# A change to a kernel

A Trainium2 kernel in Tile. Each change is traced through the code before it is run; then its result is given, and at the end why.

## The inputs

From the reference program:

~~~python
D_MODEL = 1024
BATCH = 1
SEQ = 512
DEPTH = 1
MEM_LEN = 256
ML_HEADS = 4
ML_DQK = 64
ML_DV = 128
ML_CONV = 4
ML_CHUNK = 64
ML_W = ML_HEADS * ML_DV
ML_QK_W = 2 * ML_HEADS * ML_DQK
RW_HEADS = 8
RW_DH = 64
RW_W = RW_HEADS * RW_DH
RW_DECAY_LORA = 64
RW_AAA_LORA = 64
RW_GATE_LORA = 128
RW_IN_W = 3 * RW_W + RW_DECAY_LORA + RW_AAA_LORA + RW_GATE_LORA
RW_SIZES = (RW_W, RW_W, RW_W, RW_DECAY_LORA, RW_AAA_LORA, RW_GATE_LORA)
RW_GN_EPS = 64e-5
CA_HEADS = 4
CA_DH = 128
CA_W = CA_HEADS * CA_DH
N_BRANCH = 3
IN_SIZES = (ML_QK_W, ML_W, ML_W, ML_HEADS, ML_HEADS, RW_IN_W, CA_W, N_BRANCH * D_MODEL)
D_IN = sum(IN_SIZES)
N_EXPERTS = 32
TOP_K = 4
D_FF = 1024
SWIGLU_LIMIT = 7.0
SWIGLU_ALPHA = 1.702
MOE_BLOCK = 128
DN_ALPHA = (2 * DEPTH) ** 0.25
DN_BETA = (8 * DEPTH) ** -0.25
LN_EPS = 1e-5
kernel_name = 'hybrid_mlstm_rwkv7_xattn_moe_deepnorm'
~~~

The reference program's inputs, by name, type and shape:

~~~text
x: float32 [1, 512, 1024]
mem: float32 [1, 256, 1024]
ln_in_g: float32 [1024]
ln_in_b: float32 [1024]
mem_ln_g: float32 [1024]
mem_ln_b: float32 [1024]
w_in: float32 [1, 1024, 6920]
ml_conv_w: float32 [1, 4, 512]
ml_conv_b: float32 [1, 512]
ml_ig_b: float32 [1, 4]
ml_fg_b: float32 [1, 4]
ml_norm_g: float32 [1, 512]
rw_mu: float32 [1, 1792]
rw_w0: float32 [1, 512]
rw_w_up: float32 [1, 64, 512]
rw_a0: float32 [1, 512]
rw_a_up: float32 [1, 64, 512]
rw_g_up: float32 [1, 128, 512]
rw_kk: float32 [1, 512]
rw_ka: float32 [1, 512]
rw_rk: float32 [1, 8, 64]
rw_ln_g: float32 [1, 512]
rw_ln_b: float32 [1, 512]
ca_w_kv: float32 [1, 1024, 1024]
gate_b: float32 [1, 3072]
w_br_ml: float32 [1, 512, 1024]
w_br_rw: float32 [1, 512, 1024]
w_br_ca: float32 [1, 512, 1024]
w_o: float32 [1, 1024, 1024]
ln1_g: float32 [1, 1024]
ln1_b: float32 [1, 1024]
router_w: float32 [1, 1024, 32]
router_b: float32 [1, 32]
w_gu: float32 [1, 32, 1024, 2048]
b_gu: float32 [1, 32, 2048]
w_dn: float32 [1, 32, 1024, 1024]
b_dn: float32 [1, 32, 1024]
ln2_g: float32 [1, 1024]
ln2_b: float32 [1, 1024]
~~~

## The kernel

This version passes the check below. Parts that the changes do not touch are left out, as marked.

~~~python
from contextlib import ExitStack
import numpy as np
import concourse.bass as bass
import concourse.bacc as bacc
import concourse.tile as tile
from concourse import mybir
from concourse._compat import with_exitstack
from concourse.bass_utils import run_bass_kernel_spmd
from concourse.masks import make_identity
F32 = mybir.dt.float32
F32R = mybir.dt.float32r
I32 = mybir.dt.int32
# ... lines 13 to 18 left out
DS = bass.ds
D = 1024
S = 512
M = 256
NE = 32
DFF = 1024
P = 128
# ... lines 26 to 41 left out
MANUAL = dict(engines={mybir.EngineType.PE})
# ... lines 43 to 46 left out
def kernel_fn(ctx, tc, A, out, dbg=None, upto=99):
    nc = tc.nc
    V, G, SC, PE = nc.vector, nc.gpsimd, nc.scalar, nc.tensor
# ... lines 50 to 53 left out
    wr = wrs.enter_context(tc.tile_pool(name="wr", bufs=1, side="right"))
# ... lines 55 to 63 left out
    def act(o, i, f, bias=0.0, scale=1.0, **kw):
        return SC.activation(o, i, f, bias=bias, scale=scale, **kw)
    def split(H, L, src):
        act(H, src, AF.Copy)
        V.tensor_tensor(L, src, H.bitcast(F32), op=OP.subtract)
    def mm3(ps, l, r, start, stop):
        PE.matmul(ps, l[1], r[0], start=start, stop=False)
        PE.matmul(ps, l[0], r[0], start=False, stop=False)
        PE.matmul(ps, l[0], r[1], start=False, stop=stop)
# ... lines 73 to 85 left out
    min_ = [ld.tile([P, D], F32, name="min", tag="xin", bufs=6) for _ in range(2)]
    xin = [ld.tile([P, D], F32, name="xin", tag="xin", bufs=6) for _ in range(4)]
# ... lines 88 to 91 left out
    G.memset(ones, 1.0)
    mhalf = const.tile([P, 16], F32, name="mhalf")
    G.memset(mhalf, -0.5)
    ident = const.tile([P, P], F32, name="ident")
    make_identity(nc, ident)
    def rsq(o, var, eps, n):
        G.tensor_scalar(o, var, eps, None, op0=OP.add)
        G.tensor_tensor(o, o, mhalf[:, 0:n], op=OP.pow)
# ... lines 100 to 109 left out
        V.tensor_scalar(dst, src, s[0], s[1], op0=OP.subtract, op1=OP.mult)
# ... lines 111 to 114 left out
    G.iota(idx_pm, pattern=[[1, P]], base=0, channel_multiplier=-1, allow_small_or_imprecise_dtypes=True)
    pcol = const.tile([P, 1], F32, name="pcol")
    G.iota(pcol, pattern=[[0, 1]], base=0, channel_multiplier=1, allow_small_or_imprecise_dtypes=True)
    frow = const.tile([P, P], F32, name="frow")
    G.iota(frow, pattern=[[1, P]], base=0, channel_multiplier=0, allow_small_or_imprecise_dtypes=True)
    def pv(name, i=0, n=1):
        return par[:, POFF[name] + i:POFF[name] + i + n]
    class Order:
# ... lines 123 to 125 left out
        def spawn(self, *gens):
            for g in gens:
                self.live.append([g, self.now])
# ... lines 129 to 134 left out
        def prep(self, i):
            while self.prepped <= i and self.prepped < len(self.units):
# ... lines 137 to 164 left out
                if self.due(x[1]):
                    try:
                        w = next(x[0])
                        x[1] = self.now + w if isinstance(w, (int, float)) else w
                    except StopIteration:
                        self.live.remove(x)
                    return True
            return False
        def run(self, until=None, drain=False):
            while (self.live if not (until or drain) else
                   drain and (self.live or self.pos < len(self.units)) or until and until not in self.done):
                if self.step() or self.stream():
                    continue
                t = [x[1] for x in self.live if isinstance(x[1], (int, float))]
                t += [self.done[x[1]] + 1.0 for x in self.live if isinstance(x[1], str) and x[1] in self.done]
                assert t, ("stuck", [x[1] for x in self.live], self.pos)
                self.now = max(self.now, min(t))
    S_ = Order()
    def bcast(t, ap):
        n = ap.shape[-1]
        nc.gpsimd.dma_start(t, bass.AP(tensor=ap.tensor, offset=ap.offset, ap=[[0, P], [1, n]]))
        return t
    spawn, run, done = S_.spawn, S_.run, S_.done
    def mm(o, l, r, start=True, stop=True):
        S_.cost(o, l, r)
        PE.matmul(o, l, r, start=start, stop=stop)
    def tr(o, i, idn):
        S_.cost(o, i, idn)
        PE.transpose(o, i, idn)
    def m3(ps, l, r, start, stop):
        mm(ps, l[1], r[0], start, False)
        mm(ps, l[0], r[0], False, False)
        mm(ps, l[0], r[1], False, stop)
    yes = lambda: True
    def unit(name, src, c0, x, evac, n=S, ready=yes, K=D):
        kt = K // P
        w = 1024 // kt
        def load():
            raw = wr.tile([P, kt, w], F32, name="wraw", tag="wraw", bufs=WB)
            nc.sync.dma_start(raw, src[:, c0:c0 + w].rearrange("(k p) c -> p k c", p=P))
            return raw
        def prep():
            raw = early.pop(name, None)
            raw = load() if raw is None else raw
            H = wr.tile([P, kt, w], F32R, name="wH", tag="wH", bufs=2)
            L = wr.tile([P, kt, w], F32R, name="wL", tag="wL", bufs=2)
            split(H, L, raw)
            return H, L
        def go(u):
            H, L = u["w"]
            xx = x()
            for q in range(0, w, P):
                ps = mmps()
                for k in range(kt):
                    m3(ps[:, 0:n], (H[:, k, q:q + P], L[:, k, q:q + P]),
                       (xx[0][:, k, :], xx[1][:, k, :]), k == 0, k == kt - 1)
                    if k % 2 and k < kt - 1:
                        yield 1
                g = evac(ps[:, 0:n], q // P)
                if g is not None:
                    spawn(g)
                if q + P < w:
                    yield 1
        S_.units.append(dict(name=name, prep=prep, run=go, ready=ready, load=load))
# ... lines 229 to 235 stand in the diff
    qk_d, v_d, og_d = keep("qk_d", (4, S)), keep("v_d", (4, 4, P)), keep("og_d", (4, S))
    gt_d, hc_d = keep("gt_d", (8, S)), keep("hc_d", (4, S))
    mr_d, bs_d = (dram.tile([n, S], F32, name=f"rows{n}") for n in (4, 8))
    def spt(name="spt"):
        return sp.tile([P, S], F32, name=name, tag="sp", bufs=5)
    def spill(dst, t):
        nc.gpsimd.dma_start(dst, t)
    xnT = (xnp.tile([P, 8, S], F32R, name="xnH"), xnp.tile([P, 8, S], F32R, name="xnL"))
    mnT = (mnp.tile([P, 8, M], F32R, name="mnH"), mnp.tile([P, 8, M], F32R, name="mnL"))
    xa_d = dram.tile([S, D], F32, name="xa_d")
    def ln_T(tiles, dst, g, b, k):
        n = len(tiles) * P
        tp = tps()
        for i, t in enumerate(tiles):
            tr(tp[:, i * P:(i + 1) * P], t[:, k * P:(k + 1) * P], ident)
        f = ld.tile([P, 512], F32, name="xf", tag="xf", bufs=3)
        act(f[:, 0:n], tp[:, 0:n], AF.Identity, bias=pv(b, k), scale=pv(g, k))
        act(dst[0][:, k, :], f[:, 0:n], AF.Copy)
        V.tensor_tensor(dst[1][:, k, :], f[:, 0:n], dst[0][:, k, :].bitcast(F32), op=OP.subtract)
    ommu = const.tile([P, 14], F32, name="ommu")
    omka = const.tile([P, 4], F32, name="omka")
    hsel = sp.tile([P, 4, 8], F32, name="hsel")
    before = const.tile([P, P], F32, name="before")
    cum = sp.tile([P, P], F32, name="cum")
    scmask = sp.tile([P, P], F32, name="scmask")
    id64 = sp.tile([P, 64], F32, name="id64")
    def consts_a():
        tp = tps()
        tr(tp[:, 0:32], pin[0], ident[0:32, 0:32])
        act(par[:, 0:32], tp[:, 0:32], AF.Copy)
    def consts_b():
        tp = tps()
        tr(tp[:, 0:NPAR - 32], pin[1], ident[0:NPAR - 32, 0:NPAR - 32])
        act(par[:, 32:NPAR], tp[:, 0:NPAR - 32], AF.Copy)
        V.tensor_scalar(ommu, pv("rw_mu", 0, 14), -1.0, 1.0, op0=OP.mult, op1=OP.add)
        V.tensor_scalar(omka, pv("rw_ka", 0, 4), -1.0, 1.0, op0=OP.mult, op1=OP.add)
        V.tensor_scalar(before, idx_pm, 0.0, None, op0=OP.is_gt)
        V.tensor_scalar(cum, idx_pm, 0.0, None, op0=OP.is_ge)
        pmod = const.tile([P, 1], F32, name="pmod")
        V.tensor_scalar(pmod, pcol, 64.0, -64.0, op0=OP.is_ge, op1=OP.mult)
        V.tensor_tensor(pmod, pmod, pcol, op=OP.add)
        V.tensor_scalar(scmask[:, 0:64], frow[:, 0:64], pmod, None, op0=OP.is_gt)
        V.tensor_scalar(scmask[:, 64:128], frow[:, 0:64], pmod, None, op0=OP.is_ge)
        V.tensor_scalar(id64, frow[:, 0:64], pmod, None, op0=OP.is_equal)
        pdiv = const.tile([P, 1], F32, name="pdiv")
        V.tensor_scalar(pdiv, pcol, 64.0, None, op0=OP.is_ge)
        for j in range(4):
            V.tensor_scalar(hsel[:, j, :], frow[:, 0:8], -2.0 * j, pdiv, op0=OP.add, op1=OP.is_equal)
    flags = {}
    def ln_x():
        yield LX[0]
        s = []
        for i, t in enumerate(xin):
            mu, rs = ln_stats(t, ld)
            nm = ld.tile([P, 1], F32, name="nm", tag="nm", bufs=4)
            G.tensor_scalar(nm, mu, rs, -1.0, op0=OP.mult, op1=OP.mult)
            s.append((t, rs, nm))
            yield LX[1]
            if i:
                t, rs, nm = s[i - 1]
                act(t, t, AF.Identity, bias=nm, scale=rs)
                yield LX[2]
        t, rs, nm = s[3]
        act(t, t, AF.Identity, bias=nm, scale=rs)
        yield LX[3]
        for k in range(8):
            ln_T(xin, xnT, "ln_in_g", "ln_in_b", k)
            if k == 0:
                gB, bB = (bcast(ld.tile([P, D], F32, name=n, tag="xin", bufs=6), a)
# ... lines 305 to 308 left out
        for i in (2, 0, 3, 1):
            e = V if i < 2 else G
# ... lines 311 to 316 left out
    def ev_km(j):
        def ev(ps, _):
            t = spt()
            act(t[:, 0:M], ps, AF.Copy)
            spill(km_d[:, j, :], t[:, 0:M])
        return ev
    def ev_vm(j):
        def ev(ps, _):
            t = spt()
            act(t[:, 0:M], ps, AF.Copy)
            def post():
# ... lines 328 to 332 left out
                act(u[:, 0:M], tp[:, 0:M], AF.Copy)
# ... lines 334 to 349 left out
    for k in range(8):
# ... lines 351 to 353 left out
        if k == 3:
            S_.prep(1)
            params(nc.sync, [n for n, _ in PARAMS if n not in first])
    spawn(ln_x())
    run()
    run(until="vm3")
# ... lines 360 to 376 left out
    G.memset(fgb, 0.0)
# ... lines 378 to 380 left out
    G.memset(ZT, 0.0)
# ... lines 382 to 387 left out
    def tmp(n, bufs=2):
# ... lines 389 to 391 left out
    for i in range(2):
        G.memset(shs[i][:, 0:1], 0.0)
        G.memset(ws[i][:, :, 0:1], 0.0)
    def shift(dst, ps, j):
        sh = shs[j % 2]
        act(sh[:, 1:], ps, AF.Copy, scale=pv("rw_mu", j))
        V.scalar_tensor_tensor(dst, ps, ommu[:, j:j + 1], sh[:, 0:S], op0=OP.mult, op1=OP.add)
    def ev_wdad(ps, _):
        shift(wdad, ps, 12)
        act(wdad[0:64, :], wdad[0:64, :], AF.Tanh)
    def ev_gd(ps, _):
# ... lines 403 to 408 left out
    G.memset(oneh, 0.0)
    G.memset(oneh[:, :, 0:1], 1.0)
    ops_ = {}
    def ev_rk(n, j):
        def ev(ps, _):
# ... lines 414 to 417 left out
    def ev_vr(j):
        return lambda ps, _: shift(vF[:, j, :], ps, 8 + j)
# ... lines 420 to 426 left out
    def front(j):
# ... lines 428 to 430 left out
        act(sq, k, AF.Square, scale=pv("rw_kk", j))
        ps = tps()
        mm(ps, lr[64:128, j * P:(j + 1) * P], wdad[64:128, :])
        act(a, ps, AF.Sigmoid, bias=pv("rw_a0", j))
        ps = tps()
# ... lines 436 to 443 left out
        act(w[:, :, 1:65], w[:, :, 1:65], AF.Exp, scale=-EH)
        act(rin, rin, AF.Ln)
        act(rin, rin, AF.Exp, scale=-0.5)
# ... lines 447 to 460 left out
        V.tensor_tensor(kn, kn, a, op=OP.mult)
# ... lines 462 to 465 left out
        V.tensor_tensor(k, k, a, op=OP.mult)
# ... lines 467 to 471 left out
        for pb in range(2):
# ... lines 473 to 478 left out
            act(AT[:, :, 2 * j + pb, :], tp[:, 0:256].rearrange("p (i t) -> p i t", i=4), AF.Copy)
# ... lines 480 to 482 left out
        if j == 0:
            act(bs, bps[0:8, :], AF.Copy)
# ... lines 485 to 489 left out
    def ev_plain(dst, j, f, **kw):
        def ev(ps, _):
# ... lines 492 to 495 left out
    def ev_conv(j):
        def ev(ps, _):
            xp = sp.tile([P, S + 3], F32, name="xp", tag="xp")
            G.memset(xp[:, 0:3], 0.0)
            act(xp[:, 3:], ps, AF.Copy)
# ... lines 501 to 509 left out
    def ev_v(h):
        def ev(ps, _):
            t = spt()
            act(t, ps, AF.Copy)
            def post():
# ... lines 515 to 519 left out
                act(u, tp, AF.Copy)
# ... lines 521 to 525 left out
    def gate_prep():
        wg = wr.tile([P, 8, P], F32, name="wg", tag="wraw", bufs=WB)[:, :, 0:8]
# ... lines 528 to 532 left out
        for a, b in ((0, 0), (32, 4)):
            split(wgH[:, :, a:a + 4], wgL[:, :, a:a + 4], wg[:, :, b:b + 4])
# ... lines 535 to 537 left out
        ps = mmps()
# ... lines 539 to 545 left out
    def ml_gates(gr):
# ... lines 547 to 551 left out
        act(tg.rearrange("p a b -> p (a b)"), tp[:, 0:144], AF.Copy)
# ... lines 553 to 557 left out
        act(y, ab, AF.Exp, scale=-1.0)
        V.tensor_scalar(den, y, 2.0, None, op0=OP.add)
        V.reciprocal(den, den)
        V.tensor_tensor(z, y, den, op=OP.mult)
        V.tensor_tensor(z2, z, z, op=OP.mult)
# ... lines 563 to 567 left out
        V.tensor_tensor(sr, sr, z, op=OP.mult)
        V.scalar_tensor_tensor(lf, f, 0.0, sr, op0=OP.min, op1=OP.subtract)
# ... lines 570 to 577 left out
        V.tensor_tensor(at_, ig, Bt, op=OP.subtract)
# ... lines 579 to 588 left out
        act(em, em, AF.Exp, scale=-1.0)
# ... lines 590 to 592 left out
    for j in range(4):
        unit(f"cq{j}", w_in, C_CA + j * P, X_, ev_plain(qc_d, j, AF.Copy))
    S_.units.append(dict(name="ifg", prep=gate_prep, run=gate_run, ready=yes))
# ... lines 596 to 602 left out
    def gate_units(b, js):
        def ev(j):
            def f(ps, _):
# ... lines 606 to 612 left out
        for j in js:
            unit(f"gt{b}{j}", w_in, C_GATE + b * D + j * P, X_, ev(j), ready=yes if b == 2 else has("lt"))
    def branch(b, w, q):
        def ev(ps, jj):
            j = 2 * q + jj
            g = gts.pop((b, j), None)
# ... lines 619 to 633 left out
    def heads():
# ... lines 635 to 638 left out
        act(hselT.rearrange("a b c -> a (b c)"), tp[0:8, :], AF.Copy)
# ... lines 640 to 647 left out
    def inverse():
# ... lines 649 to 680 left out
        for cp in range(2):
            lo, hi = 64 * cp, 64 * cp + 32
            for b in range(2):
# ... lines 684 to 687 left out
                act(Y[hi:hi + 32, 16 * b:16 * b + 16, :], ps[hi:hi + 32, :].rearrange("p (a b) -> p a b", a=16), AF.Copy)
                yield IY
        for cp in range(2):
            lo, hi = 64 * cp, 64 * cp + 32
            for b in range(2):
# ... lines 693 to 696 left out
                act(ZT[lo:lo + 32, 16 * b:16 * b + 16, 32:64], ps[lo:lo + 32, :].rearrange("p (a b) -> p a b", a=16),
                    AF.Copy, scale=-1.0)
# ... lines 699 to 705 left out
    def ca_scores(hd, ps):
        for i in range(4):
# ... lines 708 to 714 left out
            act(p, s[:, 0:M], AF.Exp, bias=mx, scale=csc, accum_out=sm)
            V.reciprocal(sm, sm)
            V.tensor_scalar(p, p, sm, None, op0=OP.mult)
            ps.append(p)
            yield CY
    def ca_out(hd, ps):
        pT = cap.tile([P, 2, S], F32, name="pT", tag="pT", bufs=2)
        for m in range(2):
# ... lines 723 to 725 left out
            act(pT[:, m, :], tp, AF.Copy)
# ... lines 727 to 731 left out
        act(f, o, AF.Copy)
# ... lines 733 to 759 left out
    def operands():
        for c in range(8):
# ... lines 762 to 777 left out
            if cp == 0:
# ... lines 779 to 782 left out
                act(PB[:, :, 0:64], t2.rearrange("p (h t) -> p h t", h=8), AF.Copy)
# ... lines 784 to 786 left out
                UVs = [qp.tile([P, 8, 64], F32, name="UV", tag="UV", bufs=4) for _ in range(2)]
                for q in range(2):
                    act(UVs[q][64 * q:64 * q + 64, :, :], t3[64 * q:64 * q + 64, :].rearrange("p (h t) -> p h t", h=8), AF.Copy)
# ... lines 790 to 795 left out
            act(QKt, t1, AF.Copy)
# ... lines 797 to 799 left out
            act(PB[t0:t0 + 64, :, 64:128], bv[t0:t0 + 64, :].rearrange("p (h t) -> p h t", h=8), AF.Copy)
            yield 1.0
            Wn = qp.tile([P, 8, 64], F32, name="Wn", tag="Wn", bufs=2)
            for b in range(2):
# ... lines 804 to 808 left out
                act(Wn[u0:u0 + 64, 4 * b:4 * b + 4, :], w3[:, :, 0:64], AF.Copy, scale=-1.0)
# ... lines 810 to 827 left out
    def normed(i, ops):
        on = qp.tile([P, 8, 64], F32, name="on", tag="on", bufs=2)
        for pb in range(2):
            act(on[:, pb:8:2, :], ops[pb][:, 0:256].rearrange("p (j v) -> p j v", j=4), AF.Copy)
# ... lines 832 to 841 left out
        V.tensor_tensor(on, on, rs.unsqueeze(2).to_broadcast([P, 8, 64]), op=OP.mult)
# ... lines 843 to 846 left out
        act(oT[:, :, i * P:(i + 1) * P], tp.rearrange("p (j t) -> p j t", j=4), AF.Copy)
        prog["on"] = i + 1
        yield 1.0
    def states():
        St = None
        for c in range(8):
# ... lines 853 to 856 left out
            SM, UV, QKt, RT, MT = ch.pop(c)
            if c < 7:
# ... lines 859 to 866 left out
                act(Sn.rearrange("p j v -> p (j v)"), sn[:, 0:256], AF.Copy)
            if cp == 0:
                ops = [psum.tile([P, 512], F32, name="ops", tag="o", bufs=2) for _ in range(2)]
# ... lines 870 to 890 left out
    def gated():
        h = htile()
        for j in range(4):
# ... lines 894 to 897 left out
            split(h[0][:, j, :], h[1][:, j, :], oT[:, j, :])
# ... lines 899 to 923 left out
    G.memset(info.bitcast(F32), 0.0)
# ... lines 925 to 929 left out
    x1_d = dram.tile([S + 1, D], F32, name="x1_d")
    acc_d = dram.tile([S + 1 + P, D], F32, name="acc_d")
    def load(b, src):
        h, ts = htile(), []
        for j in range(4):
            ts.append(spt())
            nc.gpsimd.dma_start(ts[j], src[:, j, :])
        yield HY
        for j in range(4):
            split(h[0][:, j, :], h[1][:, j, :], ts[j])
# ... lines 940 to 949 left out
    def ml_weights(hd, W):
# ... lines 951 to 953 left out
        for i in range(4):
# ... lines 955 to 959 left out
            act(e[:, t0:], e[:, t0:], AF.Exp, scale=-1.0)
            w0 = woff[i] + t0
            V.tensor_tensor(W[:, w0:woff[i] + S], e[:, t0:], kq[:, t0:], op=OP.mult)
            G.affine_select(W[:, w0:w0 + P], W[:, w0:w0 + P], pattern=[[1, P]], compare_op=OP.is_ge,
                            fill=0.0, base=0, channel_multiplier=-1)
            yield 0.7
    def ml_out(hd, W, hn):
# ... lines 967 to 969 left out
        of = mq.tile([P, 4, P], F32, name="of", tag="of", bufs=1)
        for t in range(4):
# ... lines 972 to 974 left out
            act(of[:, t, :], o[:, 0:128], AF.Copy)
# ... lines 976 to 990 left out
    def ml_end(hd, hn, h):
# ... lines 992 to 996 left out
        split(h[0][:, hd, :], h[1][:, hd, :], f)
        yield 0.5
    def ml():
# ... lines 1000 to 1008 left out
        for n in range(6):
# ... lines 1010 to 1012 left out
            if 0 <= n - 1 < 4:
                hns[n - 1] = mq.tile([P, 4, P], F32, name="hn", tag="hn", bufs=2)
                yield from ml_out(n - 1, Ws.pop(n - 1), hns[n - 1])
            if n - 2 >= 0:
# ... lines 1017 to 1019 left out
                yield from ml_end(n - 2, hns.pop(n - 2), h)
        hs[0] = h
        flags["h0"] = 1
    def router():
# ... lines 1024 to 1027 left out
        G.memset(z, 0.0)
# ... lines 1029 to 1040 left out
                mm(o, ones, w[:, k, :], start=k == 0, stop=k == 7)
        V.tensor_tensor(c0, c0, tp[:, 0:NE], op=OP.add)
        V.tensor_scalar(c1, tp[:, 64:64 + NE], -1.0, None, op0=OP.mult)
    with tc.manual_schedule(**MANUAL):
        spawn(ml(), load(2, hc_d), router())
        run()
    mls.close()
    wos = [ctx.enter_context(ExitStack()) for _ in range(2)]
    wo = {}
    for n in (1, 0):
        p = wos[n].enter_context(tc.tile_pool(name=f"wop{n}", bufs=1))
        wo[n] = [p.tile([P, 8, 512], F32R, name=f"wo{t}{n}") for t in "HL"]
    def wo_unit(n, q):
        def prep():
            raw = wr.tile([P, 8, P], F32, name="wraw", tag="wraw", bufs=WB)
            c = n * 512 + q * P
            nc.sync.dma_start(raw, A["w_o"][0][:, c:c + P].rearrange("(k p) c -> p k c", p=P))
            split(wo[n][0][:, :, q * P:(q + 1) * P], wo[n][1][:, :, q * P:(q + 1) * P], raw)
        S_.units.append(dict(name=f"wo{n}{q}", prep=prep, run=lambda u: iter(()), ready=yes))
    def w_ml(q):
        branch(0, A["w_br_ml"][0], q)
        for j in (2 * q, 2 * q + 1):
            wo_unit(j // 4, j % 4)
    for q in range(4):
        gate_units(0, range(2 * q + (q > 0), min(2 * q + 3, 8)))
        w_ml(q)
    def y_split():
        nonlocal yH, yL
        yield "gt07"
        yH = xnp.tile([P, 8, S], F32R, name="yH", tag="xnH")
        yL = xnp.tile([P, 8, S], F32R, name="yL", tag="xnL")
        for q in range(4):
            yield f"br0{q}"
            for j in (2 * q, 2 * q + 1):
                split(yH[:, j, :], yL[:, j, :], yT[:, j, :])
    yH = yL = None
    spawn(y_split())
    with tc.manual_schedule(**MANUAL):
        run(drain=True)
    starts = ctx.enter_context(ExitStack())
    starts.enter_context(tc.manual_schedule())
    wrs.close()
    late = ctx.enter_context(tc.tile_pool(name="late", bufs=1, side="right"))
    xr = late.tile([P, 4, D], F32, name="xr")
    xrs = [xr[:, i, :] for i in range(4)]
    for i in range(4):
        nc.sync.dma_start(xrs[i], xa_d[i * P:(i + 1) * P, :])
    bHL = late.tile([P, 1536], F32R, name="bHL")
    rings = [ctx.enter_context(tc.tile_pool(name="ring", bufs=1, side="right"))]
    raws, todo = [], []
    slots = list(range(RB + RB2 + 1))
    def source(it):
        if it[0] == "G":
            _, job, n, b = it
            return job["wgu"][b * 512:(b + 1) * 512, n * 512:(n + 1) * 512]
        return it[1]["wdn"][it[2] * 256:(it[2] + 1) * 256, :]
    def fetch():
        src = source(todo.pop(0))
        n = src.shape[0] // P
        i = slots.pop(0)
        slots.append(i)
        if i < RB + RB2:
            raw = rings[i >= RB].tile([P, n, 2048 // n], F32, name="eraw", tag="eraw", bufs=RB2 if i >= RB else RB)
        else:
# ... lines 1105 to 1111 stand in the diff
        for e in range(NE + 1):
            job, last = jobs[e] if e < NE else None, jobs[e - 1] if e else None
            g = [("G", job, n, b) for n in range(4) for b in range(2)] if job else []
            if e == 0:
                plan += g[0:2] + [("E",)] + g[2:3] + [("F",)] + g[3:4] + [("S", 2)] + g[4:6] + [("I", 2)] + g[6:7]
            else:
                plan += [("S", e + 2)] + g[0:2] + [("T", last)] + g[2:3] + [("I", e + 2)]
                plan += [("D", last, q) for q in range(4)] + ([("Y",)] if e == NE - 1 else []) + g[3:7]
            plan += ([("R",)] if e == 1 else []) + ([("X", jobs[e + 1])] if e + 1 < NE else []) + g[7:]
        return jobs, plan
    bts = ctx.enter_context(ExitStack())
    bt = bts.enter_context(tc.tile_pool(name="bt", bufs=1, side="right"))
    braw = bt.tile([P, 1536], F32, name="braw")
    nc.gpsimd.dma_start(braw[0:32, :], A["b_gu"][0][:, 0:1536])
    nc.gpsimd.dma_start(braw[64:96, 0:512], A["b_gu"][0][:, 1536:2048])
    nc.gpsimd.dma_start(braw[64:96, 512:1536], A["b_dn"][0])
    jobs, plan = expert_plan()
    todo += [it for it in plan if it[0] in "GD"]
    for _ in range(RB):
        fetch()
    yx = yp.tile([P, 4, D], F32, name="yx", tag="yT")
    hT = [yx[:, i, :].rearrange("p (k t) -> p k t", k=8) for i in range(2)]
    g1, b1 = bcast(yx[:, 2, :], A["ln1_g"][0]), bcast(yx[:, 3, :], A["ln1_b"][0])
    cps = psum.tile([P, 512], F32, name="cps", tag="mm", bufs=3)
    st, wps, mvs, rss, ohs = {}, {}, {}, {}, {}
    def wo_half(i, n, ks=range(8)):
        if ks[0] == 0:
            wps[i, n] = psum.tile([P, 512], F32, name="wo", tag="o", bufs=2)
        for k in ks:
            mm3(wps[i, n], (yH[:, k, i * P:(i + 1) * P], yL[:, k, i * P:(i + 1) * P]),
                (wo[n][0][:, k, :], wo[n][1][:, k, :]), k == 0, k == 7)
    def add_half(i, n):
        h = xrs[i][:, n * 512:(n + 1) * 512]
        V.scalar_tensor_tensor(h, h, ALPHA, wps.pop((i, n)), op0=OP.mult, op1=OP.add)
        if n == 0:
            st[i] = late.tile([P, 2, 6], F32, name="st", tag="st", bufs=4)
        V.bn_stats(st[i][:, n, :], h)
    def stats(i):
        mvs[i] = late.tile([P, 2], F32, name="mv", tag="mv", bufs=2)
        V.bn_aggr(mvs[i], st[i].rearrange("p a b -> p (a b)"))
        rss[i] = late.tile([P, 1], F32, name="rs", tag="rs", bufs=2)
        rsq(rss[i], mvs[i][:, 1:2], LN_EPS, 1)
    def turned(i, b):
        tp = tps()
        for k in range(4):
            PE.transpose(tp[:, k * P:(k + 1) * P], xrs[i][:, (4 * b + k) * P:(4 * b + k + 1) * P], ident)
        act(hT[i % 2][:, 4 * b:4 * b + 4, :].rearrange("p k t -> p (k t)"), tp, AF.Copy)
    def logits(i):
        wps["l", i] = ps = mmps("logits")
        for k in range(8):
            PE.matmul(ps[:, 0:NE], hT[i % 2][:, k, :], rwt[:, k, :], start=k == 0, stop=k == 7)
    def choose(i):
        l = lg[:, i, :]
        V.scalar_tensor_tensor(l, c1, mvs[i][:, 0:1], wps.pop(("l", i))[:, 0:NE], op0=OP.mult, op1=OP.add)
        V.scalar_tensor_tensor(l, l, rss[i], c0, op0=OP.mult, op1=OP.add)
        V.max(v8[:, i, :], l)
        V.max_index(i8[:, i, :], v8[:, i, :], l)
        V.tensor_copy(ixf[:, i, :], i8[:, i, 0:4])
        V.tensor_tensor(gt4[:, i, :], v8[:, i, 0:4], v8[:, i, 0:1].to_broadcast([P, 4]), op=OP.subtract)
        act(gt4[:, i, :], gt4[:, i, :], AF.Exp, accum_out=gs[:, i:i + 1])
        oh = ohs[i] = late.tile([P, 4, NE], F32, name="oh", tag="oh", bufs=4)
        V.tensor_tensor(oh, frow[:, 0:NE].unsqueeze(1).to_broadcast([P, 4, NE]),
                        ixf[:, i, :].unsqueeze(2).to_broadcast([P, 4, NE]), op=OP.is_equal)
        V.tensor_reduce(mask[:, i, :], oh.rearrange("p j e -> p e j"), axis=AX.X, op=OP.add)
    def places(i):
        o = cps[:, i * NE:(i + 1) * NE]
        PE.matmul(o, before, mask[:, i, :], start=True, stop=i == 0)
        if i:
            PE.matmul(o, ones, msum[:, i - 1, :], start=False, stop=True)
# ... lines 1181 to 1185 left out
    def gates(i, eng=G):
        oh = ohs.pop(i)
# ... lines 1188 to 1194 left out
    def x1_rows(i):
        x = xrs[i]
        if i < 3:
            ln_hat(x, x, (mvs[i][:, 0:1], rss[i]))
            G.tensor_tensor(x, x, g1, op=OP.mult)
            G.tensor_tensor(x, x, b1, op=OP.add)
        else:
            V.scalar_tensor_tensor(x, x, mvs[i][:, 0:1], g1, op0=OP.subtract, op1=OP.mult)
            V.scalar_tensor_tensor(x, x, rss[i], b1, op0=OP.mult, op1=OP.add)
    def keep_x1(i):
        nc.sync.dma_start(x1_d[1 + i * P:1 + (i + 1) * P, :], xrs[i])
        nc.sync.dma_start(acc_d[1 + i * P:1 + (i + 1) * P, :], xrs[i])
        if i == 1:
            fetch()
    turns = {}
    def turn(name, tiles):
        turns[name] = turns.get(name, -1) + 1
        return tiles[turns[name] % len(tiles)]
    def pick(eng, Sx, i, pos, base=0):
        if base:
            eng.tensor_scalar(Sx[:, i, :], frow, float(base), pos, op0=OP.add, op1=OP.is_equal)
        else:
            eng.tensor_scalar(Sx[:, i, :], frow, pos, None, op0=OP.is_equal)
    def rows_of(tb):
        f = ep.tile([P, 1], F32, name="tf", tag="tf", bufs=4)
        ii = ep.tile([P, 2], I32, name="ti", tag="ti", bufs=4)
        V.tensor_scalar(f, tb, 0.5, None, op0=OP.is_lt)
        V.scalar_tensor_tensor(ii[:, 0:1], f, BIG, tb, op0=OP.mult, op1=OP.add)
        V.scalar_tensor_tensor(ii[:, 1:2], f, dumrow, tb, op0=OP.mult, op1=OP.add)
        return ii
    def gate_of(tb):
        g = ep.tile([P, 2], F32, name="tg", tag="tg", bufs=4)
        V.tensor_copy(g[:, 0:1], tb[:, 0:1])
        V.tensor_tensor(g[:, 1:2], g[:, 0:1], tb[:, 1:2], op=OP.add)
        return g[:, 1:2]
    def tables(eng, Sx, pos, inf, base):
        for i in range(4):
            pick(eng, Sx, i, pos(i), base)
        yield
        tb = tps("tb")
        for i in range(4):
            PE.matmul(tb[:, 0:4], Sx[:, i, :], inf(i), start=i == 0, stop=i == 3)
        yield rows_of(tb[:, 0:1]), gate_of(tb[:, 1:3])
    def gather(gi):
        xg = turn("xg", xgs)
        G.indirect_dma_start(xg, None, x1_d[:, :], bass.IndirectOffsetOnAxis(ap=gi, axis=0),
                             bounds_check=S, oob_is_err=False)
        return xg
    def transposed(t, o):
        for b in range(2):
            tp = tps()
            for k in range(4):
                PE.transpose(tp[:, k * P:(k + 1) * P], t[:, (4 * b + k) * P:(4 * b + k + 1) * P], ident)
            split(o[0][:, 4 * b:4 * b + 4, :].rearrange("p k t -> p (k t)"),
                  o[1][:, 4 * b:4 * b + 4, :].rearrange("p k t -> p (k t)"), tp)
        return o
    def high():
        raw = raws.pop(0)
        H = ep.tile(list(raw.shape), F32R, name="eH", tag="eH", bufs=LH + 1)
        act(H, raw, AF.Copy)
        return raw, H
    def rest(raw, H, eng=V):
        L = ep.tile(list(H.shape), F32R, name="eL", tag="eL", bufs=LL + 1)
        eng.tensor_tensor(L, raw, H.bitcast(F32), op=OP.subtract)
        return H, L
# ... lines 1260 to 1276 stand in the diff
        V.tensor_scalar(gl, pv2[:, :, 0], 7.0, None, op0=OP.min)
        V.tensor_scalar(ln, pv2[:, :, 1], 7.0, -7.0, op0=OP.min, op1=OP.max)
# ... lines 1279 to 1297 stand in the diff
        y = y_
        for n in range(2):
            act(y[:, n * 512:(n + 1) * 512], job["pd"][n], AF.Copy, scale=job["gate"])
        G.indirect_dma_start(acc_d[:, :], bass.IndirectOffsetOnAxis(ap=job["si"], axis=0), y, None,
                             bounds_check=S + P, oob_is_err=True, compute_op=OP.add)
    def turned_back(SxT, Sx):
        tp = tps()
        for i in range(4):
            PE.transpose(tp[:, i * P:(i + 1) * P], Sx[:, i, :].bitcast(F32), ident)
        act(SxT.rearrange("p i t -> p (i t)"), tp, AF.Copy)
    def gated_rows(job, yy):
# ... lines 1309 to 1327 stand in the diff
            for f in list(later):
                if f:
                    f.pop(0)()
                if not f:
# ... lines 1332 to 1344 stand in the diff
                it[1]["hT"] = transposed(it[1]["h"], ops[2])
            elif it[0] == "X":
                it[1]["x"] = transposed(it[1]["xg"], turn("x", ops[0:2]))
            else:
                do[it[0]](*it[1:])
    steps = {}
    def select(eng, e):
        jobs[e]["sel"] = turn("sel", sels)
        eng.tensor_scalar(jobs[e]["sel"], ones, id32[:, e:e + 1], None, op0=OP.mult)
    def first(e, eng=G):
        if e < NE:
            jobs[e]["Sx"] = turn("Sx", Sxs)
            steps[e] = tables(eng, jobs[e]["Sx"], lambda i: posm[:, i, e:e + 1], lambda i: info[:, i, e, :], 0)
            next(steps[e])
            select(eng, e)
    def second(e):
        if e < NE:
            ii, jobs[e]["gate"] = next(steps.pop(e))
            jobs[e]["si"] = ii[:, 1:2]
            jobs[e]["xg"] = gather(ii[:, 0:1])
    big = rt.tile([P, 2], F32, name="big")
    trips = rt.tile([P, 1], I32, name="trips")
    pos_d = dram.tile([P, 4, NE], F32, name="pos_d")
    inf_d = dram.tile([P, 4, NE, 4], F32, name="inf_d")
    id_d = dram.tile([P, NE], F32, name="id_d")
    def rounds():
        tot = tps("tot")
        PE.matmul(tot[:, 0:NE], ones, msum[:, 3, :], start=True, stop=True)
        V.tensor_reduce(big[:, 0:1], tot[:, 0:NE], axis=AX.X, op=OP.max)
        V.tensor_scalar(big[:, 1:2], big[:, 0:1], float(CAP), None, op0=OP.is_gt)
        V.tensor_copy(trips, big[:, 1:2])
        nc.gpsimd.dma_start(pos_d[:, :, :], posm)
        nc.gpsimd.dma_start(inf_d[:, :, :, :], info.bitcast(F32))
        nc.gpsimd.dma_start(id_d[:, :], id32)
    id32 = late.tile([P, NE], F32, name="id32")
    for r in range(0, P, 32):
        V.tensor_copy(id32[r:r + 32, :], ident[r:r + 32, r:r + 32])
    dumrow = late.tile([P, 1], F32, name="dumrow")
    V.tensor_scalar(dumrow, pcol, float(S + 1), None, op0=OP.add)
    Sx0 = late.tile([P, 4, P], F32R, name="Sx0")
# ... lines 1385 to 1393 stand in the diff
    for _ in range(RB2):
        fetch()
    wo_half(0, 1)
    add_half(0, 1)
    stats(0)
    wo_half(1, 1)
    turned(0, 0)
    turned(0, 1)
    x1_rows(0)
    add_half(1, 1)
    stats(1)
    wo_half(2, 1, range(4))
    logits(0)
    turned(1, 0)
    turned(1, 1)
    choose(0)
    keep_x1(0)
    x1_rows(1)
    wo_half(2, 1, range(4, 8))
    logits(1)
    places(0)
    add_half(2, 1)
    stats(2)
    wo_half(3, 1, range(3))
    turned(2, 0)
    turned(2, 1)
    choose(1)
    x1_rows(2)
    keep_x1(1)
    wo_half(3, 1, range(3, 6))
    places(1)
    for i in range(2):
        pick(V, Sx0, i, posm[:, i, 0:1])
    logits(2)
    turned(3, 0)
    choose(2)
    keep_x1(2)
    wo_half(3, 1, range(6, 8))
    add_half(3, 1)
    stats(3)
    places(2)
    turned(3, 1)
    wos[1].close()
    ep = ctx.enter_context(tc.tile_pool(name="ep", bufs=1))
    xhH = xnp.tile([P, 32, P], F32R, name="xhH", tag="xnH")
    xhL = xnp.tile([P, 32, P], F32R, name="xhL", tag="xnL")
    ops = [(xhH[:, 8 * i:8 * i + 8, :], xhL[:, 8 * i:8 * i + 8, :]) for i in range(3)]
    Sxs = [xhH[:, 24 + 4 * i:28 + 4 * i, :] for i in range(2)]
    sels = [xhL[:, 24 + i, :] for i in range(4)]
    xgs = [yx[:, i, :] for i in range(2)]
    gls = [(yx[:, 2, 512 * i:512 * i + 256], yx[:, 2, 512 * i + 256:512 * i + 512]) for i in range(2)]
    h_, y_ = yx[:, 3, :], ep.tile([P, D], F32, name="y")
    highs.append(high())
    x1_rows(3)
    keep_x1(3)
    logits(3)
    choose(3)
    pick(V, Sx0, 2, posm[:, 2, 0:1])
    places(3)
    pick(V, Sx0, 3, posm[:, 3, 0:1])
    tb = tps("tb")
    for i in range(4):
        PE.matmul(tb[:, 0:2], Sx0[:, i, :], info[:, i, 0, 0:4:3], start=i == 0, stop=i == 3)
    ii = rows_of(tb[:, 0:1])
    jobs[0]["si"], jobs[0]["xg"] = ii[:, 1:2], gather(ii[:, 0:1])
    select(V, 0)
    slots.insert(1, RB + RB2 + 1)
    ahead()
    for i in range(4):
        gates(i)
    def late_gates():
        first(1)
    def late_tables():
        tb = tps("tb")
        for i in range(4):
            PE.matmul(tb[:, 0:2], Sx0[:, i, :], info[:, i, 0, 1:3], start=i == 0, stop=i == 3)
        jobs[0]["gate"] = gate_of(tb)
        second(1)
    fins = []
    def ending():
        fins.extend(rings[1].tile([P, 2, D], F32, name="fin", tag="eraw", bufs=RB2) for _ in range(3))
        for i in range(4):
            nc.sync.dma_start(fins[i // 2][:, i % 2, :], acc_d[1 + i * P:1 + (i + 1) * P, :])
        for i, n in enumerate(("ln2_g", "ln2_b")):
            bcast(fins[2][:, i, :], A[n][0])
        jobs[-1]["SxT"] = xhL[:, 28:32, :]
        turned_back(jobs[-1]["SxT"], jobs[-1]["Sx"])
    work(plan, dict(S=first, I=second, R=rounds, E=late_gates, F=late_tables, Y=ending))
    fin = [fins[i // 2][:, i % 2, :] for i in range(4)]
    ln = {}
    def added(i):
        ln[i] = [(mmps if i % 2 else tps)("fs") for _ in range(2)]
        for n in range(2):
            PE.matmul(ln[i][n], ident, fin[i][:, n * 512:(n + 1) * 512], start=True, stop=False)
    def summed(i):
        ps = ln[i]
        st = ep.tile([P, 2, 6], F32, name="st", tag="st", bufs=4)
        for n in range(2):
            combined(ps[n], jobs[-1], i, n, False)
            V.bn_stats(st[:, n, :], ps[n])
        mv = ep.tile([P, 2], F32, name="mv", tag="mv", bufs=4)
        V.bn_aggr(mv, st.rearrange("p a b -> p (a b)"))
        rs = ep.tile([P, 2], F32, name="rs", tag="rs", bufs=4)
        rsq(rs[:, 0:1], mv[:, 1:2], LN_EPS / ALPHA ** 2, 1)
        G.tensor_scalar(rs[:, 1:2], mv[:, 0:1], rs[:, 0:1], -1.0, op0=OP.mult, op1=OP.mult)
        if i % 2 == 0:
            ln["o"] = rings[0].tile([P, 2, D], F32, name="last", tag="eraw", bufs=RB)
        ln[i] = ln["o"][:, i % 2, :]
        for n in range(2):
            act(ln[i][:, n * 512:(n + 1) * 512], ps[n], AF.Identity, bias=rs[:, 1:2], scale=rs[:, 0:1])
    def ended(i):
        for n in range(2):
            c = slice(n * 512, (n + 1) * 512)
            o = ln[i][:, c]
            V.tensor_tensor(o, o, fins[2][:, 0, c], op=OP.mult)
            (G if i == 0 or i < 3 and n == 0 else V).tensor_tensor(o, o, fins[2][:, 1, c], op=OP.add)
            if i == 3:
                nc.sync.dma_start(out[0, i * P:(i + 1) * P, c], o)
        if i < 3:
            nc.sync.dma_start(out[0, i * P:(i + 1) * P, :], ln[i])
    def last_norm(between=lambda: None):
        added(0)
        between()
        for i in range(5):
            if i < 4:
                summed(i)
            if i < 3:
# ... lines 1521 to 1527 stand in the diff
        with tc.For_i(0, NE, 1) as e:
            pe = ep.tile([P, 4], F32, name="pe", tag="pe")
            nc.sync.dma_start(pe, pos_d[:, :, DS(e, 1)].rearrange("p i e -> p (i e)"))
            ie = ep.tile([P, 4, 4], F32R, name="ie", tag="ie")
            ief = ep.tile([P, 4, 4], F32, name="ief", tag="ief")
            nc.sync.dma_start(ief, inf_d[:, :, DS(e, 1), :].rearrange("p i e c -> p (i e) c"))
            V.tensor_copy(ie, ief)
            ide = ep.tile([P, 1], F32, name="ide", tag="ide")
            nc.sync.dma_start(ide, id_d[:, DS(e, 1)])
            sel = turn("sel", sels)
            V.tensor_scalar(sel, ones, ide, None, op0=OP.mult)
            for base in range(CAP, S, CAP):
                t = tables(V, Sxs[0], lambda i: pe[:, i:i + 1], lambda i: ie[:, i, :], base)
                next(t)
                ii, gg = next(t)
                job = dict(wgu=A["w_gu"][0, DS(e, 1)].rearrange("e k c -> (e k) c"),
                           wdn=A["w_dn"][0, DS(e, 1)].rearrange("e k c -> (e k) c"),
                           sel=sel, gate=gg, xg=gather(ii[:, 0:1]), SxT=Sxs[1], past=True)
                p = ([("X", job)] + [("G", job, n, b) for n in range(4) for b in range(2)] + [("T", job)] +
                     [("D", job, q) for q in range(4)])
# ... lines 1548 to 1554 stand in the diff
                        combined(ps, job, i, n, True)
                        V.tensor_tensor(o, o, ps, op=OP.add)
        with tc.manual_schedule():
            last_norm()
_INS = ["x", "mem", "ln_in_g", "ln_in_b", "mem_ln_g", "mem_ln_b", "w_in", "ml_conv_w", "ml_conv_b", "ml_ig_b",
        "ml_fg_b", "ml_norm_g", "rw_mu", "rw_w0", "rw_w_up", "rw_a0", "rw_a_up", "rw_g_up", "rw_kk", "rw_ka",
        "rw_rk", "rw_ln_g", "rw_ln_b", "ca_w_kv", "gate_b", "w_br_ml", "w_br_rw", "w_br_ca", "w_o", "ln1_g",
        "ln1_b", "router_w", "router_b", "w_gu", "b_gu", "w_dn", "b_dn", "ln2_g", "ln2_b"]
def kernel(**inputs):
    nc = bacc.Bacc("TRN2", target_bir_lowering=False, num_devices=1)
    arrays = {}
    aps = {}
    for n in _INS:
        a = np.ascontiguousarray(np.asarray(inputs[n]))
        arrays[f"in_{n}_dram"] = a
        aps[n] = nc.dram_tensor(f"in_{n}_dram", a.shape, mybir.dt.from_np(a.dtype), kind="ExternalInput").ap()
    out = nc.dram_tensor("out_0_dram", (1, S, D), F32, kind="ExternalOutput").ap()
    with tile.TileContext(nc) as tc:
        kernel_fn(tc, aps, out)
    r = run_bass_kernel_spmd(nc, [arrays], core_ids=[0])
    return r.results[0]["out_0_dram"]
~~~

## The check

Each version is built for the chip and then run in the instruction-level simulator with its race detector on. The run must end, and the outputs must be finite and agree with the reference within bounds. A version can fail by a data race, a semaphore race, a deadlock, NaN or inf, wrong values, a read of memory that it has not written, or a refusal by the build. The simulator fills memory that was never written with NaN and refuses most reads of bytes that still belong to an earlier tile. Tile gives a tile its slot at its first write; tiles of one tag take their slots in the order in which the code first writes them, while other ready work may be reordered; a deadlock over slots is found when the kernel is built.

## Change 1, to the kernel above

~~~diff
--- before.py
+++ after.py
@@ -229,7 +229,7 @@
     early = {}
     w_in = A["w_in"][0]
     LX = (1.0, 1.0, 1.0, 1.5)
-    WB, RB, RB2, LH, LL = 3, 5, 4, 2, 1
+    WB, RB, RB2, LH, LL = 3, 6, 5, 3, 2
     def keep(name, n):
         return dram.tile([P] + list(n), F32, name=name, tag=name)
     km_d, vm_d, qc_d = keep("km_d", (4, M)), keep("vm_d", (2, 512)), keep("qc_d", (4, S))
@@ -1105,7 +1105,8 @@
             i = 2 * (i - RB - RB2)
             raw = xr[:, i:i + 2, :] if n == 2 else xr[:, i:i + 2, :].rearrange("p a (b c) -> p (a b) c", b=2)
         nc.sync.dma_start(raw, src.rearrange("(k p) c -> p k c", p=P))
-        raws.append(raw)
+        for j in range(0, n, n // 2):
+            raws.append(raw[:, j:j + n // 2, :])
     def expert_plan():
         jobs = [dict(wgu=A["w_gu"][0, e], wdn=A["w_dn"][0, e]) for e in range(NE)]
         plan = [("X", jobs[0])]
@@ -1260,17 +1261,17 @@
     def biased(ps, sel, n):
         r, c = 64 * (n // 3), n % 3 * 512
         PE.matmul(ps, sel[r:r + 64, :], bHL[r:r + 64, c:c + 512], start=True, stop=False)
-    def up(job, n, b, w):
-        if b == 0:
+    def up(job, n, b, j, w):
+        if b == 0 and j == 0:
             job["ps"] = mmps("gu")
             biased(job["ps"], job["sel"], n)
             if n == 0:
                 job["h"] = h_
         ps, x = job["ps"], job["x"]
-        for k in range(4):
-            kk = 4 * b + k
+        for k in range(2):
+            kk = 4 * b + 2 * j + k
             mm3(ps, (x[0][:, kk, :], x[1][:, kk, :]), (w[0][:, k, :], w[1][:, k, :]), False, kk == 7)
-        if b == 0:
+        if kk < 7:
             return None
         pv2 = ps.rearrange("p (c two) -> p c two", two=2)
         gl, ln = turn("gl", gls)
@@ -1279,19 +1280,18 @@
         job["left"] = [lambda: act(gl, gl, AF.Gelu_apprx_sigmoid),
                        lambda: V.scalar_tensor_tensor(job["h"][:, n * 256:(n + 1) * 256], ln, 1.0, gl, op0=OP.add, op1=OP.mult)]
         return job["left"]
-    def down(job, q, w):
-        if q == 0:
+    def down(job, q, j, w):
+        if q == 0 and j == 0:
             job["pd"] = [mmps("dn") if job.get("past") else psum.tile([P, 512], F32, name="dn", tag="o", bufs=2)
                          for _ in range(2)]
             for n in range(2):
                 biased(job["pd"][n], job["sel"], 4 + n)
         hT = job["hT"]
-        for k in range(2):
-            kk = 2 * q + k
-            for n in range(2):
-                mm3(job["pd"][n], (hT[0][:, kk, :], hT[1][:, kk, :]),
-                    (w[0][:, k, n * 512:(n + 1) * 512], w[1][:, k, n * 512:(n + 1) * 512]), False, kk == 7)
-        if q < 3:
+        kk = 2 * q + j
+        for n in range(2):
+            mm3(job["pd"][n], (hT[0][:, kk, :], hT[1][:, kk, :]),
+                (w[0][:, 0, n * 512:(n + 1) * 512], w[1][:, 0, n * 512:(n + 1) * 512]), False, kk == 7)
+        if kk < 7:
             return
         if "SxT" in job:
             return
@@ -1309,19 +1309,19 @@
         job["yy"] = yy
         for n in range(2):
             c = slice(n * 512, (n + 1) * 512)
-            act(yy[:, 0, c], job["pd"][n], AF.Copy, scale=job["gate"])
-            V.scalar_tensor_tensor(yy[:, 1, c], job["pd"][n], job["gate"], yy[:, 0, c].bitcast(F32),
+            act(yy[0][:, c], job["pd"][n], AF.Copy, scale=job["gate"])
+            V.scalar_tensor_tensor(yy[1][:, c], job["pd"][n], job["gate"], yy[0][:, c].bitcast(F32),
                                    op0=OP.mult, op1=OP.subtract)
     def combined(ps, job, i, n, start):
         for t in range(2):
-            PE.matmul(ps, job["SxT"][:, i, :], job["yy"][:, t, n * 512:(n + 1) * 512], start=start and t == 0, stop=t == 1)
+            PE.matmul(ps, job["SxT"][:, i, :], job["yy"][t][:, n * 512:(n + 1) * 512], start=start and t == 0, stop=t == 1)
     highs, lows, later = [], [], []
     def ahead():
         while raws and len(highs) + len(lows) <= LH:
             highs.append(high())
         while highs and len(lows) <= LL:
             lows.append(rest(*highs.pop(0)))
-        while todo and len(raws) + len(highs) < len(slots):
+        while todo and (len(raws) + len(highs) + 1) // 2 < len(slots):
             fetch()
     def work(plan, do):
         def follow():
@@ -1332,13 +1332,14 @@
                     later.remove(f)
         for it in plan:
             if it[0] in "GD":
-                ahead()
-                follow()
-                ahead()
-                w = lows.pop(0)
-                f = up(*it[1:], w) if it[0] == "G" else down(*it[1:], w)
-                if f:
-                    later.append(f)
+                for j in range(2):
+                    ahead()
+                    follow()
+                    ahead()
+                    w = lows.pop(0)
+                    f = up(*it[1:], j, w) if it[0] == "G" else down(*it[1:], j, w)
+                    if f:
+                        later.append(f)
             elif it[0] == "T":
                 while it[1]["left"]:
                     it[1]["left"].pop(0)()
@@ -1385,9 +1386,8 @@
     for i in range(4):
         wo_half(i, 0)
         add_half(i, 0)
-        if i < 2:
-            r = 64 * i
-            split(bHL[r:r + 32, :], bHL[r + 32:r + 64, :], braw[r:r + 32, :])
+        r, c = 64 * (i // 2), slice(i % 2 * 768, i % 2 * 768 + 768)
+        split(bHL[r:r + 32, c], bHL[r + 32:r + 64, c], braw[r:r + 32, c])
     bts.close()
     wos[0].close()
     rings.append(ctx.enter_context(tc.tile_pool(name="ring2", bufs=1, side="right")))
@@ -1521,7 +1521,7 @@
                 added(i + 1)
             if i:
                 ended(i - 1)
-    last_norm(lambda: gated_rows(jobs[-1], rings[1].tile([P, 2, D], F32R, name="yy", tag="eraw", bufs=RB2)))
+    last_norm(lambda: gated_rows(jobs[-1], [ep.tile([P, D], F32R, name="eL", tag="eL", bufs=LL + 1) for _ in range(2)]))
     starts.close()
     slots[:] = range(RB)
     with tc.For_i(0, nc.values_load(trips[0:1, 0:1], min_val=0, max_val=1), 1):
@@ -1548,7 +1548,7 @@
                 todo.extend(it for it in p if it[0] in "GD")
                 work(p, {})
                 turned_back(job["SxT"], Sxs[0])
-                gated_rows(job, ep.tile([P, 2, D], F32R, name="eL", tag="eL", bufs=LL + 1))
+                gated_rows(job, [ep.tile([P, D], F32R, name="eL", tag="eL", bufs=LL + 1) for _ in range(2)])
                 for i in range(4):
                     for n in range(2):
                         ps, o = tps(), fin[i][:, n * 512:(n + 1) * 512]
~~~

### Trace

1. The diff hunk by hunk.
 - Constants: `RB` 5 to 6, `RB2` 4 to 5, `LH` 2 to 3, `LL` 1 to 2.
 - `fetch`: one DMA per ring tile as before, but two half views are appended to `raws`.
 - `up` and `down`: a piece index `j` is added, with two k blocks per piece for G and one for D.
 - `gated_rows` and `combined`: `yy` becomes a list of two [P, D] tiles.
 - `ahead`: the fetch condition becomes `(len(raws) + len(highs) + 1) // 2 < len(slots)`.
 - `work`: two pieces per G or D item.
 - `bHL` split: four half-width splits in place of two.
 - First `last_norm`: `yy` moves from `rings[1]` tag `eraw` to `ep` tag `eL`.
 - Overflow loop: `yy` becomes two `eL` tiles in place of one.

2. Piece shapes. A G source is 512 x 512, so n = 4 and the loop gives j = 0, 2, two views [P, 2, 512]. A D source is 256 x 1024, so n = 2 and the views are [P, 1, 1024]. `high` takes `list(raw.shape)`, so eH and eL tiles are 4 KiB each. In `up`, `kk = 4 * b + 2 * j + k` runs 0,1 / 2,3 / 4,5 / 6,7. In `down`, `kk = 2 * q + j` runs 0 to 7 and `w[0][:, 0, ...]` is the only row. All eight k blocks are used once, and `kk == 7` sets stop once. The bias matmul starts each bank at `b == 0 and j == 0`, or `q == 0 and j == 0`. The sums are unchanged.

3. Does a fetch reuse a ring slot whose old tile has unread pieces? By `ep` opening, 6 + 5 + 1 fetches have used slots 0 to 11, giving 24 pieces. The insert gives [0, 12, 1, ..., 11]. By the fetch loop of the first `ahead`, four highs (one of them made just before it) and three rests have been formed and u = 21, so (21+1)//2 = 11 < 13 and slot 0 is fetched; its two pieces are already rested. Then u = 23 gives 12 and slot 12 is fetched (`xr[:, 2:4]`, after `keep_x1(3)`). Then u = 25 gives 13 and fetching stops. The rounding up counts a half-read tile as live, so the rotation only reuses tiles whose readers are all traced.

4. eH and eL counts in the main plan. At most `len(highs) + len(lows)` = 4 eH tiles are pending, against bufs LH + 1 = 4. At most 3 lows are pending, against LL + 1 = 3. A popped `w` has its matmuls traced in the same pass, before the next `ahead`. The main stream does not over-hold its slots.

5. `h_` is shared by all jobs: can the multiply of job e+1, n = 0, overwrite it before `T`? The plan is g[0:2], `("T", last)`, g[2:3]. The list returns only from b = 1, j = 1, where kk = 7. Its lambdas run from `follow`, which is next called at g[2], after `T`. The previous job's n = 3 list is emptied by the four `follow` calls of g[0:2]. The order holds.

6. `ending` takes three `rings[1]` tiles at `Y`. There are 384 fetches; 375 items are consumed by then. From fetch 12 on, the position is (k - 12) mod 13. The last nine, k = 375 to 383, sit in slots 11, 0, 12, 1, 2, 3, 4, 5, 6. The next ring2 slots in turn are 7, 8 and 9, holding k = 371 to 373, all read. So the fins get slots at once.

7. `bHL`: i = 0 and 1 give r = 0 with columns 0:768 and 768:1536; i = 2 and 3 give r = 64 with the same halves. The whole of what the old code wrote is written, before `bts.close()`, with the same start partitions.

8. Space. The rings grow by 8 KiB each. eH goes from 3 x 8 to 4 x 4 KiB and eL from 2 x 8 to 3 x 4 KiB, so `ep` shrinks by 12 KiB. When ring2 opens, `bt` (6 KiB) and `wop0` (32 KiB) have gone. Net growth once `ep` is open is 4 KiB. Several pool lines are left out, so the total cannot be formed; some risk stays.

9. Lifetime of the moved `yy`. The first `last_norm` calls `gated_rows(jobs[-1], [ep.tile(... tag="eL", bufs=LL + 1) for _ in range(2)])`, and this sets `job["yy"] = yy`. Who reads it last? `summed` calls `combined(ps[n], jobs[-1], i, n, False)`, which reads `job["yy"][t]`. `last_norm()` is called a second time inside the overflow `For_i`, after the expert loop, without a `between`. So `jobs[-1]["yy"]` has readers after the whole inner loop. Nothing printed resets it: the loop's `job` is a fresh dict. The old code kept it in `rings[1]`, while the loop's fetches, with `slots[:] = range(RB)`, use only `rings[0]`.

10. What does the loop need from `eL`? The tag has 3 slots and two stay held by `jobs[-1]["yy"]` until the second `last_norm`. Inside the loop `rest` asks for up to three eL tiles per `ahead`. If the allocator gives any free slot, these might squeeze through the one remaining slot, each waiting for the previous matmuls. That alone is not a certain stop.

11. Then `gated_rows(job, [ep.tile(... tag="eL" ...) for _ in range(2)])` needs two at once. `act(yy[0][:, c], ...)` writes the first. `V.scalar_tensor_tensor(yy[1][:, c], ..., yy[0][:, c].bitcast(F32), ...)` needs a second slot while the first is still live for that read and for `combined(ps, job, i, n, True)`, which reads both. Four live tiles meet three slots. The second write waits on a release of `jobs[-1]["yy"]`, whose last reader follows the loop, and that reader follows this write. No order of ready work frees a slot.

12. Does the runtime trip count save it? `trips` may be 0, but the loop body is traced and scheduled at build in any case. The slot cycle is therefore met there on every input.

13. Weighing. Piece indexing, ring rotation, `h_` ordering, the fins and the bias split hold. Space is a smaller doubt. The certain fault is `jobs[-1]["yy"]` living in `eL` across the overflow loop, which needs more slots than the tag has. The forecast is a slot deadlock, reported when the kernel is built.

Verdict before the run: it deadlocks (chance of passing: 5 in 100).

### Result

The version deadlocked.

~~~text
DeadlockException: Deadlock detected!
Tile eL_17180 (needed by I-17105, BassTileLoopBlock from kernel.py::1528) is waiting for a slot of tag 'eL' (without tag= or offset=, a tile's tag is its name) of pool 'ep' (bufs=3); only 2 of that tag's slots are held (by eL_16977, eL_16978), but this control-flow block can't start until as many are free as its body uses.
If the tiles on a line above must be live at the same time, raise bufs= for their tag or give some of them another tag.
  line 1572, in kernel: with tile.TileContext(nc) as tc:
~~~

## Trying a fix

Step 9 found it: `eL_16977` and `eL_16978` are the two tiles of `jobs[-1]["yy"]`, and `eL_17180` belongs to the loop block. With bufs=3 only one slot is free at its start. The pair needs storage outside `eL`; one `rings[1]` tile supplies it.

~~~diff
--- before.py
+++ after.py
@@ -1522,5 +1522,6 @@
             if i:
                 ended(i - 1)
-    last_norm(lambda: gated_rows(jobs[-1], [ep.tile([P, D], F32R, name="eL", tag="eL", bufs=LL + 1) for _ in range(2)]))
+    yjoin = rings[1].tile([P, 2, D], F32R, name="yy", tag="eraw", bufs=RB2)
+    last_norm(lambda: gated_rows(jobs[-1], [yjoin[:, t, :] for t in range(2)]))
     starts.close()
     slots[:] = range(RB)
~~~

The three `fins` and this tile hold four of the five `rings[1]` slots across the loop, whose fetches use only `rings[0]`. All three `eL` slots are then free at the loop's start, and its own `yy` pair needs two after `lows` is empty. No pool grows. The remaining risk is a fault hidden behind the deadlock, chiefly the space total that left-out pool lines conceal, or the loop's demand on another tag. Chance of passing: 85 in 100.

The patched version passed the check.

The run confirms that the first `last_norm` pair, kept out of `eL`, lets the build finish, and that the check passes in the simulator; the patched version was not run on a chip. The patch cures the fault. The message also names a larger `bufs=` for the tag, which was not tried. It gives up one part of the change, the move of the first `yy` out of `rings[1]`, and keeps the list form. The overflow loop's own `eL` pair needs no mending: its last reads are in the same loop.

## Why change 1 failed

The deciding rule comes from the message: where the tiles that hold slots of a tag are not used in its body, as here, a control-flow block cannot start until as many slots of that tag are free as its body uses. A tile that was written before the block and is read again after it, by a read that depends on the block's work, stays held while the block waits, so where such tiles leave too few slots free, the wait has no end. Before the change, `yy` lay under a tag and pool from which the expert loop takes no tile, and no `eL` tile outlived the main stream.

On a chip. The build stops while the instructions are being ordered, so no program exists and nothing reaches a chip.

The trace in hindsight. The forecast was right, and step 9 decided it. Step 10 is false in "That alone is not a certain stop": the message makes the loop block wait until its body's whole need is free, so 1 free slot stops it. Step 11 is false in "The second write waits on a release": it is the loop block that waits, before any write in the body. Its count of four tiles against three slots holds. Step 10's "If the allocator gives any free slot" was a guess, and step 8 rested on left-out lines. The patched version, with the same constants, settles step 8's space doubt.

To carry over. When a change moves a buffer to another pool tag, look for readers after a later control-flow block, and check that the slots still held leave as many free as that block's body uses.
